# A change to a kernel

A Trainium2 kernel in Tile for eight cores. Each change is traced through the code before it is run; then its result is given, and at the end why.

## The inputs

From the reference program:

~~~python
D_MODEL = 1024
BATCH = 1
SEQ = 256
DEPTH = 2
GRID_W = 64
CTX_LEN = 256
N_MIXERS = 3
N_MOD = 6
EPS = 1e-6
S5_GROUP = 16
S5_GROUPS = D_MODEL // S5_GROUP
S5_STATE = 64
N_DIRS = 2
DT_MIN = 1e-3
DT_MAX = 1e-1
POOL_WINDOWS = (2, 4, 8, 16)
POOL_GROUPS = len(POOL_WINDOWS)
POOL_WIDTH = D_MODEL // POOL_GROUPS
FNET_GROUPS = 4
FNET_WIDTH = D_MODEL // FNET_GROUPS
D_FF = 2816
N_EXPERTS = 8
TOP_K = 2
D_FF_EXPERT = 3584
N_S5_LAYERS = (DEPTH - 1) // N_MIXERS + 1
N_POOL_LAYERS = (DEPTH - 2) // N_MIXERS + 1
N_FNET_LAYERS = (DEPTH - 3) // N_MIXERS + 1
N_DENSE_LAYERS = (DEPTH + 1) // 2
N_MOE_LAYERS = DEPTH // 2
kernel_name = "hybrid_s5_pool_fourier_moe_dit"
~~~

The reference program's inputs, by name, type and shape, before any split over the cores:

~~~text
x: bfloat16 [1, 256, 1024]
c: bfloat16 [1, 1024]
ctx: bfloat16 [1, 256, 1024]
c_ctx: bfloat16 [1024]
ada_w: bfloat16 [2, 1024, 6144]
ada_b: bfloat16 [2, 6144]
norm_mix: bfloat16 [2, 1024]
norm_ffn: bfloat16 [2, 1024]
norm_final: bfloat16 [1024]
s5_lambda_re: bfloat16 [1, 2, 64, 64]
s5_lambda_im: bfloat16 [1, 2, 64, 64]
s5_log_step: bfloat16 [1, 2, 64]
s5_b_re: bfloat16 [1, 2, 64, 64, 16]
s5_b_im: bfloat16 [1, 2, 64, 64, 16]
s5_c_re: bfloat16 [1, 2, 64, 16, 64]
s5_c_im: bfloat16 [1, 2, 64, 16, 64]
s5_d: bfloat16 [1, 1024]
s5_glu_w: bfloat16 [1, 1024, 1024]
s5_glu_b: bfloat16 [1, 1024]
pool_w: bfloat16 [1, 4, 256, 256]
pool_b: bfloat16 [1, 1024]
pool_scale: bfloat16 [1, 1024]
fnet_w: bfloat16 [0, 1024, 1024]
fnet_b: bfloat16 [0, 1024]
ffn_w_gate: bfloat16 [1, 1024, 2816]
ffn_w_up: bfloat16 [1, 1024, 2816]
ffn_w_down: bfloat16 [1, 2816, 1024]
moe_router: bfloat16 [1, 1024, 8]
moe_w_gate: bfloat16 [1, 8, 1024, 3584]
moe_w_up: bfloat16 [1, 8, 1024, 3584]
moe_w_down: bfloat16 [1, 8, 3584, 1024]
~~~

## The kernel

This version passes the check below. Parts that the changes do not touch are left out, as marked.

~~~python
import contextlib
import numpy as np
import ml_dtypes
import concourse.bass as bass
from concourse import mybir
DBG = None
BF = mybir.dt.bfloat16
F32 = mybir.dt.float32
ALU = mybir.AluOpType
ACTF = mybir.ActivationFunctionType
S3 = ("core_a", "core_b", "hbm")
EPS = 1e-6
def input_shard_spec():
    g = (None, None, S3)
    return {
        "s5_lambda_re": g + (None,),
        "s5_lambda_im": g + (None,),
        "s5_log_step": g,
        "s5_b_re": g + (None, None),
        "s5_b_im": g + (None, None),
        "s5_c_re": g + (None, None),
        "s5_c_im": g + (None, None),
# ... lines 23 to 32 left out
def _consts():
    kk = np.tile(np.concatenate([7.0 - np.arange(8), [1.0, 8.0, 0.5], 8.0 * np.arange(64)]), (128, 1))
    kk[64:, 0:8] = np.arange(8)
    f32 = kk.astype(np.float32)
    iota = np.tile(np.arange(256), (128, 1))
    ident = np.eye(128)
# ... lines 39 to 55 left out
    ones = np.ones((128, 128))
# ... lines 57 to 62 left out
def kernel(tc, ins, outs):
    nc = tc.nc
    V, A, PL, T, SP = nc.vector, nc.scalar, nc.gpsimd, nc.tensor, nc.sync
    out = outs[0]
    dep = mybir.DependencyInfo(mybir.DependencyClass.Sync, mybir.DependencyReason.DATA)
    def after(i, m):
        tc.add_manual_dep(i.ins, m.ins.name, dep, reason="pace")
        return i
    def dump(name, ap):
        if DBG is None:
            return
        t = nc.dram_tensor("dbg_" + name, list(ap.shape), ap.dtype, kind="Internal")
        DBG[name] = "dbg_" + name
        SP.dma_start(out=t[:] if len(ap.shape) == 1 else t[:], in_=ap)
    pid_sp = SP.partition_id()
    pid_v = V.partition_id()
# ... lines 79 to 82 left out
    m4_d = nc.inline_tensor(np.ascontiguousarray(np.tile(np.eye(32), (4, 4)).astype(np.float32)), name="cst_m4")
# ... lines 84 to 91 left out
    ):
        def psa(shape=(128, 512), dt=F32):
            return PSA.tile(list(shape), dt, name="pa", tag="pa")
        def psb(shape=(128, 1024), dt=F32):
            return PSB.tile(list(shape), dt, name="pb", tag="pb")
        cur = {"A": 57344, "B": 114688, "G": 43008, "W": 28672}
        def ralloc(reg, shape, dt, name):
            n = int(np.prod(shape[1:])) * (4 if dt == F32 else 2)
            t = R.tile(list(shape), dt, name=name, tag=name, offset=cur[reg])
            cur[reg] += (n + 31) // 32 * 32
            lim = {"A": 114688, "B": 172032, "G": 57344, "W": 43008}[reg]
            assert cur[reg] <= lim, (name, cur[reg])
            return t
        def ct(shape, dt, name, off):
            return C.tile(list(shape), dt, name=name, tag=name, offset=off)
        def pt(shape, dt, name):
            return P.tile(list(shape), dt, name=name, tag=name)
        RB0 = RBP.tile([128, 2048], BF, name="RB0")
        RB1 = RBP.tile([128, 2048], BF, name="RB1")
        adag = RBP.tile([128, 8, 18], F32, name="adag")
        cf = pt([128, 75], F32, "cf")
        cb = pt([128, 1280], BF, "cb")
        kk = cf[:, 0:75]
        iota = cb[:, 1024:1280]
        ident = cb[:, 0:128]
# ... lines 117 to 119 left out
        ones = cb[:, 896:1024]
        es = contextlib.ExitStack()
        cc = es.enter_context(tc.collective(replica_groups=[list(range(8))], shared_outs=[RB0[:], RB1[:], adag[:]], sems=11))
        def ag(dst, src, i, pat, rearr=False):
            kw = {"rearrange": pat} if rearr else {"repeat": pat}
            inc = cc.remote_dma_broadcast_einops(dst, src, remote_sem=cc.sems[i], **kw)
            return cc.wait_inc(cc.sems[i], inc, acquire=[dst])
        ccol = pt([128, 2, 8], BF, "ccol")
        lam = ralloc("G", [8, 2, 128], BF, "lam")
# ... lines 129 to 137 left out
        zer = pt([1, 128], BF, "zer")
# ... lines 139 to 142 left out
        A.dma_start(out=cb[:, 0:128], in_=cb_d[:, 0:128])
# ... lines 144 to 147 left out
        X = ralloc("B", [128, 4, 1024], BF, "X")
# ... lines 149 to 169 left out
        def lawb(l, h):
            SP.dma_start(out=awb[:, l, :, 384 * h : 384 * h + 384], in_=awv[l][:, :, bass.ds(pid_sp * 768 + 384 * h, 384)])
        def lvb(l):
            SP.dma_start(out=vr[41 + 6 * l : 47 + 6 * l], in_=ins["ada_b"][l, bass.ds(pid_sp * 768, 768)].rearrange("(t p) -> t p", p=128))
# ... lines 174 to 191 left out
        poolw = pt([128, 8, 256], BF, "poolw")
# ... lines 193 to 196 left out
        wg, wu, wd = [None] * 4, [None] * 4, [None] * 4
        def load_gu(i, up, qs, m=None):
            wl, src, base, nm = (wu, usrc, 57344, "wu%d") if up else (wg, gsrc, 0, "wg%d")
            if wl[i] is None:
                wl[i] = R.tile([128, 8, 896], BF, name=nm % i, tag=nm % i, offset=base + 14336 * i)
            t = wl[i]
            for a_, b_ in qs:
                d_ = SP.dma_start(out=t[:, a_:b_], in_=src[:, a_:b_, 896 * i : 896 * i + 896])
                if m is not None:
                    after(d_, m)
        FULL = ((0, 4), (4, 8))
        def load_d(p):
            t = R.tile([128, 28, 256], BF, name="wd%d" % p, tag="wd%d" % p, offset=114688 + 14336 * p)
            for a_, b_ in ((0, 14), (14, 28)) if p < 3 else ((0, 14), (14, 21), (21, 28)):
                SP.dma_start(out=t[:, a_:b_], in_=dsrc[:, a_:b_, 256 * p : 256 * p + 256])
            wd[p] = t
        def rsq(dst, src, n, shape, E_=PL):
            E_.tensor_scalar(dst, src, 1.0 / n, EPS, ALU.mult, ALU.add)
            PL.tensor_tensor(dst, dst, mhalf[:].to_broadcast(shape), ALU.pow)
        def warm(n, al=psa):
            wt_ = al()
            for _ in range(n):
                T.matmul(wt_[:, 0:512], ident, cb[:, 0:512], start=True, stop=True)
# ... lines 220 to 222 left out
        osel = pt([128, 2, 32], BF, "osel")
# ... lines 224 to 237 left out
        def small():
            _n[0] += 1
            return sm[:, _n[0] - 1, :]
        step = small()
        A.activation(step, lt[:, 16:24], ACTF.Exp)
        a_, yb = small(), small()
        V.tensor_tensor(a_, lre, step, ALU.mult)
        V.scalar_tensor_tensor(yb, lim, 1.0 / (2 * np.pi), step, ALU.mult, ALU.mult)
        E = ralloc("G", [128, 8, 10], F32, "E")
# ... lines 247 to 249 left out
        A.activation(th, a_, ACTF.Tanh, scale=0.5)
        sct = pt([128, 2, 8], F32, "sct")
        A.activation(sct[:], ccol[:], ACTF.Tanh, scale=0.5)
        MG = 12582912.0
        TPI = 6.283185
# ... lines 255 to 258 left out
        def phase(E_, ph_, pr_, k0, k1):
            n = k1 - k0
            E_.tensor_tensor(ph_[:, 0], yb.unsqueeze(2).to_broadcast([128, 8, n]), kk[:, k0:k1].unsqueeze(1).to_broadcast([128, 8, n]), ALU.mult)
            E_.tensor_scalar(ph_[:, 1], ph_[:, 0], 0.25, None, ALU.add)
            E_.tensor_scalar(pr_[:], ph_[:], MG, -MG, ALU.add, ALU.add)
            E_.tensor_tensor(ph_[:], ph_[:], pr_[:], ALU.subtract)
# ... lines 265 to 273 left out
        nr, t1, t2, t3, t4, l2, kr, ki = [small() for _ in range(8)]
# ... lines 275 to 280 left out
        PW = ralloc("G", [128, 2, 8, 9], F32, "PW")
# ... lines 282 to 319 left out
        def bx(t):
            return t.unsqueeze(2).to_broadcast([128, 8, 8, 16])
# ... lines 322 to 367 left out
        CY = ralloc("B", [128, 2, 8, 8, 16], BF, "CY")
# ... lines 369 to 371 left out
        def cy(E_, n1, n2, i):
            E_.tensor_tensor(n1[:], Px[:, 0, :, rev], bx(C1[:, i]), ALU.mult)
            E_.tensor_tensor(n2[:], Px[:, 1, :, rev], bx(C1[:, 1 - i]), ALU.mult)
            E_.tensor_tensor(CY[:, i], n1[:], n2[:], ALU.add if i == 0 else ALU.subtract)
# ... lines 376 to 388 left out
        U = ct([128, 8, 64], BF, "U", 4096)
# ... lines 390 to 397 left out
        def ada_t(pa_, l, t):
            for k in range(8):
                T.matmul(pa_[:, t : t + 1], awb[:, l, k, 128 * t : 128 * t + 128], scb[:, k : k + 1], start=(k == 0), stop=False)
            c_ = 41 + 6 * l + t
            T.matmul(pa_[:, t : t + 1], vr[:], ident[0:53, c_ : c_ + 1], start=False, stop=True)
        def ada_out(pa_, l):
            i_ = A.activation(adao[:, 6 * l : 6 * l + 6], pa_[:, 0:6], ACTF.Copy)
            ag(adag[:, :, 6 * l : 6 * l + 6], adao[:, 6 * l : 6 * l + 6], 8 * l, "R p f -> S p R f")
            return i_
        K2 = ralloc("W", [128, 2, 128], BF, "K2")
        def k2(d):
            pk = psa((128, 128))
            sl = slice(64 * d, 64 * d + 64)
            for g in range(8):
                o = pk[:, 16 * g : 16 * g + 16]
                T.matmul(o, Bp[sl, 0, g].rearrange("p k h -> p (k h)"), Ct[sl, 0, g], start=(g == 0), stop=False)
                T.matmul(o, Bp[sl, 1, g].rearrange("p k h -> p (k h)"), Ct[sl, 2, g], start=False, stop=(d == 1 and g == 7))
            if d == 0:
                T.matmul(pk[:], csh[:, 352:480], dgd[:], start=False, stop=True)
            return pk
# ... lines 418 to 423 left out
        G = ralloc("A", [128, 2, 8, 64], BF, "G")
        H = [ralloc("W", [128, 8, 32], BF, "H%d" % i) for i in range(2)]
# ... lines 426 to 456 left out
        after(SP.dma_start(out=wfd[:, 0:2], in_=ins["ffn_w_down"][0, 0:256].rearrange("(k p) n -> p k n", p=128)), ai0)
# ... lines 458 to 477 left out
        ada = pt([128, 2, 48], F32, "ada")
        FT = [(0, 128), (128, 128), (256, 96)]
        pYs = [psa((32, 4, 128)) for _ in range(2)]
        pbias = psa((128, 6))
        def bias_mm(i, wt):
            for f, (o, n) in enumerate(FT):
                for k in range(8):
                    T.matmul(pbias[0:n, 3 * i + f : 3 * i + f + 1], wt[:, k, o : o + n], shb[:, 0, k : k + 1], start=(k == 0), stop=(k == 7))
        def pyo(g):
            return pYs[g // 4][:, g % 4, :]
# ... lines 488 to 507 left out
        after(SP.dma_start(out=wfd[0:96, 2], in_=ins["ffn_w_down"][0, 256:352]), zi)
        after(SP.dma_start(out=poolw[:], in_=ins["pool_w"][0].rearrange("g (k p) n -> p (g k) n", p=128)), zi)
        r8 = ralloc("W", [8, 128, 8], BF, "r8")
        after(SP.dma_start(out=r8[:], in_=ins["moe_router"][0].rearrange("(k p) e -> k p e", p=128)), zi)
        after(SP.dma_start(out=cb[:, 1024:1280], in_=cb_d[:, 1024:1280]), zi)
        load_gu(0, False, ((0, 2),), zi)
        wcols = pt([128, 3, 8], F32, "wcols")
        V.scalar_tensor_tensor(wcols[:, 0], ada[:, 0, 32:40], 1.0, vc[:, 8:16], ALU.add, ALU.mult)
        own = pt([128, 2, 6], F32, "own")
        V.tensor_copy(own[:, 0], ada[:, 0, bass.ds(pid_v, 41)][:, ::8])
        gm0h = pt([128, 1], F32, "gm0h")
        V.tensor_scalar(gm0h[:], own[:, 0, 2:3], 0.5, None, ALU.mult)
# ... lines 520 to 523 left out
        def fold(E_, wt, k):
            if E_ is A:
                A.activation(wt[:, k], wt[:, k], ACTF.Copy, scale=wcols[:, 0, k : k + 1])
            else:
                V.tensor_scalar(wt[:, k], wt[:, k], wcols[:, 0, k : k + 1], None, ALU.mult)
        bias_mm(0, wfg)
        bias_mm(1, wfu)
# ... lines 531 to 540 left out
        dgp = ralloc("B", [128, 2, 8, 128], BF, "dgp")
        pg = psa((128, 256))
        for k in range(8):
            T.matmul(pg[:], gluw[:, k, :], zall[:, k, :], start=(k == 0), stop=(k == 7))
        gt = ct([128, 256], BF, "gt", 16896)
        A.activation(gt[:], pg[:], ACTF.Tanh, bias=glubh[:], scale=0.5)
        gq = ct([128, 256], F32, "gq", 15872)
        V.scalar_tensor_tensor(gq[:], gt[:], 1.0, z[:].rearrange("p c t -> p (c t)"), ALU.add, ALU.mult)
        h1b = ct([128, 256], BF, "h1b", 9728)
        hi_ = V.scalar_tensor_tensor(h1b[:], gq[:], gm0h[:], xT[:].rearrange("p c s -> p (c s)"), ALU.mult, ALU.add)
        hall = RB1[:].rearrange("p (r t) -> p r t", r=8)
# ... lines 552 to 559 left out
        A.activation(dum2[:], ident[:, 0:1], ACTF.Sqrt)
        for f, (o, n) in enumerate(FT):
            V.tensor_copy(bcol[0:n, f::3], pbias[0:n, f::3])
        fold(A, wfu, 7)
        h1 = ct([128, 256], F32, "h1", 8704)
        h1l = ct([128, 256], BF, "h1l", 10240)
        V.scalar_tensor_tensor(h1[:], gq[:], gm0h[:], xT[:].rearrange("p c s -> p (c s)"), ALU.mult, ALU.add)
        V.tensor_tensor(h1l[:], h1[:], h1b[:], ALU.subtract)
        dg0 = pt([128, 128], BF, "dg0")
        V.tensor_scalar(dg0[:], ident, own[:, 0, 5:6], None, ALU.mult)
        pr8 = psa((128, 8, 8), BF)
        for e in range(8):
            T.transpose(pr8[:, e], r8[:, :, e], ident[0:8, 0:8])
        V.tensor_copy(r9f[:].rearrange("p k e -> p e k"), pr8[:])
        warm(6)
        sq = ct([128, 8, 256], BF, "sq", 0)
        INV = ct([128, 256], F32, "INV", 14848)
        act = ct([128, 3, 256], BF, "act", 4096)
        V.tensor_tensor(sq[:, 0:5], hall[:, 0:5], hall[:, 0:5], ALU.mult)
        A.activation(sq[:, 5:8], hall[:, 5:8], ACTF.Square)
        p2s = []
        def gu(f, i, p2):
            o, n = FT[f]
            for k in range(8):
                T.matmul(p2[0:n, i, :], (wfg, wfu)[i][:, k, o : o + n], hall[:, k, :], start=(k == 0), stop=(k == 7))
        p0 = psa((128, 2, 256))
        gu(0, 0, p0)
        pss = psa((128, 2))
        for tt in range(2):
            for k in range(8):
                T.matmul(pss[:, tt : tt + 1], sq[:, k, 128 * tt : 128 * tt + 128], ones[:, 0:1], start=(k == 0), stop=(k == 7))
        rs2 = pt([128, 2], F32, "rs2")
        ivf = pt([128, 2], F32, "ivf")
        A.activation(rs2[:], pss[:], ACTF.Sqrt, bias=epsc[:], scale=1.0 / 1024)
        A.activation(dum2[:], gt[:, 0:1], ACTF.Silu)
        V.reciprocal(ivf[:], rs2[:])
        V.tensor_copy(ada[:, 1].rearrange("p (r t) -> p r t", r=8), adag[:, :, 6:12])
        gp = pt([128, 2, 8], F32, "gp")
        V.tensor_tensor(gp[:, 0], ada[:, 1, 16:24], vc[:, 32:40], ALU.mult)
        V.tensor_tensor(gp[:, 1], gp[:, 0], vc[:, 24:32], ALU.mult)
        gpb = pt([128, 2, 8], BF, "gpb")
# ... lines 601 to 605 left out
        gu(0, 1, p0)
        pin = psa((128, 256))
        for tt in range(2):
            T.matmul(pin[:, 128 * tt : 128 * tt + 128], ivf[:, tt : tt + 1].to_broadcast([128, 128]), identf[:], start=True, stop=True)
        V.tensor_copy(INV[:], pin[:])
        p1 = psa((128, 2, 256))
        gu(1, 0, p1)
        gu(1, 1, p1)
        p2 = [psa((128, 1, 256)), psb((128, 1, 256))]
        for i in range(2):
            n = 96
            for k in range(8):
                T.matmul(p2[i][0:n, 0, :], (wfg, wfu)[i][:, k, 256:352], hall[:, k, :], start=(k == 0), stop=(k == 7))
        gus = [C.tile([128, 2, 256], BF, name="gu_%d" % f, tag="gu_%d" % f, offset=(5632, 6656, 18944)[f]) for f in range(3)]
        def e1(f, p_):
            n = FT[f][1]
            V.tensor_tensor(gus[f][0:n], p_[0:n], INV[0:n].unsqueeze(1).to_broadcast([n, 2, 256]), ALU.mult)
            A.activation(gus[f][0:n, 0], gus[f][0:n, 0], ACTF.Silu, bias=bcol[0:n, f : f + 1])
        def e2(f):
            n = FT[f][1]
            V.scalar_tensor_tensor(act[0:n, f], gus[f][0:n, 1], bcol[0:n, 3 + f : 4 + f], gus[f][0:n, 0], ALU.add, ALU.mult)
# ... lines 627 to 629 left out
        V.tensor_tensor(gus[2][0:96, 0], p2[0][0:96, 0], INV[0:96], ALU.mult)
        A.activation(gus[2][0:96, 0], gus[2][0:96, 0], ACTF.Silu, bias=bcol[0:96, 2:3])
        e2(1)
        V.tensor_tensor(gus[2][0:96, 1], p2[1][0:96, 0], INV[0:96], ALU.mult)
        e2(2)
        ffo = ct([128, 8, 256], BF, "ffo", 10752)
        pda = [psa((128, 256)) for _ in range(4)]
        pdb = [psb((128, 2, 512)) for _ in range(2)]
        def down(m, f):
            o, n = FT[f]
            d_ = pda[m][:] if m < 4 else pdb[m // 2 - 2][:, m % 2, 0:256]
            T.matmul(d_, wfd[0:n, f, m * 128 : m * 128 + 128], act[0:n, f], start=(f == 0), stop=(f == 2))
        for m in range(8):
# ... lines 643 to 646 left out
        for m in range(4):
            if m % 2 == 0:
                A.activation(ffo[:, m], pda[m][:], ACTF.Copy)
            else:
                V.tensor_copy(ffo[:, m], pda[m][:])
        V.tensor_copy(ffo[:, 4:6], pdb[0][:, :, 0:256])
        fi_ = A.activation(ffo[:, 6:8], pdb[1][:, :, 0:256], ACTF.Copy)
        par = RB0[:].rearrange("p (r t) -> p r t", r=8)
        ag(par, ffo[:], 3, "R p S f -> S p R f", rearr=True)
        load_gu(2, False, ((4, 8),), fi_)
        load_gu(0, True, ((0, 1),), fi_)
        V.scalar_tensor_tensor(wcols[:, 1], ada[:, 1, 8:16], 1.0, vc[:, 0:8], ALU.add, ALU.mult)
        V.scalar_tensor_tensor(wcols[:, 2], ada[:, 1, 32:40], 1.0, vc[:, 16:24], ALU.add, ALU.mult)
        V.tensor_copy(shb[:, 1], ada[:, 1, 24:32])
        V.tensor_tensor(R9[:], r9f[:], wcols[:, 2].unsqueeze(2).to_broadcast([128, 8, 8]), ALU.mult)
        V.tensor_copy(R9o[:], R9[:, bass.ds(pid_v, 1), :])
        ph2 = psa((128, 2, 128))
        warm(2)
        pr2 = psb((128, 1024))
        for h in range(2):
            T.matmul(pr2[:, 512 * h : 512 * h + 512], ones, dgp[:, 0, 4 * h : 4 * h + 4].rearrange("p k c -> p (k c)"), start=True, stop=True)
        warm(3)
        A.activation(dum2[:], ident[:, 0:1], ACTF.Sqrt)
        def pfold(k):
            g = k // 2
            V.scalar_tensor_tensor(poolw[:, k], poolw[:, k], wcols[:, 1, k : k + 1], pr2[:, 256 * g : 256 * g + 256], ALU.mult, ALU.mult)
        for k in range(6):
            pfold(k)
        warm(3)
        for tt in range(2):
            ts_ = slice(128 * tt, 128 * tt + 128)
            T.matmul(ph2[:, tt], h1b[:, ts_], ident, start=True, stop=False)
            T.matmul(ph2[:, tt], h1l[:, ts_], ident, start=False, stop=False)
            for r in range(8):
                T.matmul(ph2[:, tt], par[:, r, ts_], dg0[:], start=False, stop=(r == 7))
        h2o = ct([128, 2, 128], BF, "h2o", 5632)
        h2i = V.tensor_copy(h2o[:], ph2[:])
        h2 = RB1[:].rearrange("p (t c) -> p t c", t=2)
        ag(RB1[:].rearrange("p (t r c) -> p t r c", t=2, r=8), h2o[:], 4, "R p t f -> S p t R f")
        xb = pt([128, 18], F32, "xb")
        jk = ct([128, 2, 128], BF, "jk", 6656)
        for tt in range(2):
            A.activation(jk[:, tt], ph2[:, tt], ACTF.Square, accum_out=xb[:, tt : tt + 1])
        ph2T = psa((128, 256), BF)
        for tt in range(2):
            T.transpose(ph2T[:, 128 * tt : 128 * tt + 128], h2o[:, tt], ident)
        h2T = ct([128, 256], BF, "h2T", 6144)
        V.tensor_copy(h2T[:], ph2T[:])
        plp = psa((128, 16))
        for tt in range(2):
            T.matmul(plp[:, 8 * tt : 8 * tt + 8], h2T[:, 128 * tt : 128 * tt + 128], R9o[:], start=True, stop=True)
        xbi = V.tensor_copy(xb[:, 2:18], plp[:])
        ag(adag[:], xb[:], 7, "R p f -> S p R f")
        load_gu(0, True, ((1, 4), (4, 8)), xbi)
        for i in range(1, 3):
            load_gu(i, True, FULL, xbi)
        load_gu(3, False, FULL)
        load_gu(3, True, FULL)
        for k in range(6, 8):
            pfold(k)
        pwT = ralloc("B", [128, 16, 128], BF, "pwT")
        for q in range(2):
            pb = psb((128, 8, 128), BF)
            for j in range(8):
                m = 8 * q + j
                g, oc, ic = m // 4, (m // 2) % 2, m % 2
                T.transpose(pb[:, j], poolw[:, 2 * g + ic, 128 * oc : 128 * oc + 128], ident)
            A.activation(pwT[:, 8 * q : 8 * q + 8], pb[:], ACTF.Copy)
        prb = psa((1, 16))
        for k in range(8):
            T.matmul(prb[:, 0:8], shb[:, 1, k : k + 1], r9f[:, k, :], start=(k == 0), stop=(k == 7))
        for k in range(8):
            T.matmul(prb[:, 8:16], gpb[:, 1, k : k + 1], R9[:, k, :], start=(k == 0), stop=(k == 7))
        ppr = psa((128, 8, 8))
        for k in range(8):
            g, ic = k // 2, k % 2
            for oc in range(2):
                T.matmul(ppr[:, k], pwT[:, 4 * g + 2 * oc + ic], R9[:, 2 * g + oc, :], start=(oc == 0), stop=(oc == 1))
        PR9 = pt([128, 2, 8, 8], BF, "PR9")
        V.tensor_copy(PR9[:, 0], ppr[:])
        V.tensor_tensor(PR9[:, 1], ppr[:], PR9[:, 0], ALU.subtract)
        rbr = pt([1, 16], F32, "rbr")
        V.tensor_copy(rbr[:], prb[:])
        rbh = pt([1, 2, 16], BF, "rbh")
        V.tensor_copy(rbh[:, 0], rbr[:])
        V.tensor_tensor(rbh[:, 1], rbr[:], rbh[:, 0], ALU.subtract)
        pmx = [[psa() for _ in range(2)] for _ in range(2)]
        for tt in range(2):
            for hh in range(2):
                T.matmul(pmx[tt][hh][:], ones, dgp[:, 1, 4 * hh : 4 * hh + 4].rearrange("p k c -> p (k c)"), start=True, stop=False)
        for tt in range(2):
            for hh in range(2):
                T.matmul(pmx[tt][hh][:], ident, h2[:, tt, 512 * hh : 512 * hh + 512], start=False, stop=False)
        ssl = pt([128, 18], F32, "ssl")
        V.tensor_reduce(ssl[:], adag[:].rearrange("p r f -> p f r"), mybir.AxisListType.X, ALU.add)
        iv2 = pt([128, 2], F32, "iv2")
        A.activation(iv2[:], ssl[:, 0:2], ACTF.Sqrt, bias=epsc[:], scale=1.0 / 1024)
        V.reciprocal(iv2[:], iv2[:])
        pmw = ct([128, 2, 4, 128], BF, "pmw", 0)
        for tt in range(2):
            V.tensor_scalar(pmw[:, tt], poolm, iv2[:, tt : tt + 1], None, ALU.mult)
        plt_ = ct([128, 8, 256], BF, "plt", 4096)
        for q in range(2):
            pp = [psb((128, 2, 2, 256)) for _ in range(1)][0]
            for qq in range(2):
                for j in range(2):
                    for tt in range(2):
                        c0 = 256 * (2 * q + qq) + 128 * j
                        T.matmul(pp[:, qq, j, 128 * tt : 128 * tt + 128], h2[:, tt, c0 : c0 + 128], pmw[:, tt, 2 * q + qq], start=True, stop=True)
            if q == 0:
                A.activation(plt_[:, 0:4], pp[:].rearrange("p a j t -> p (a j) t"), ACTF.Copy)
            else:
                V.tensor_copy(plt_[:, 4:8], pp[:].rearrange("p a j t -> p (a j) t"))
        lgc = pt([128, 2, 8], F32, "lgc")
        h3 = ct([128, 2, 1024], BF, "h3", 15872)
        ss3 = pt([128, 2, 2], F32, "ss3")
        scr3 = ct([128, 1024], BF, "scr3", 0)
        scr5 = ct([128, 1024], BF, "scr5", 2048)
        for tt in range(2):
            for hh in range(2):
                pm_ = pmx[tt][hh]
                for gg in range(2):
                    g = 2 * hh + gg
                    cs = slice(256 * g, 256 * g + 256)
                    o = pm_[:, 256 * gg : 256 * gg + 256]
                    for kq in range(2):
                        T.matmul(o, plt_[:, 2 * g + kq, 128 * tt : 128 * tt + 128], poolw[:, 2 * g + kq, :], start=False, stop=(gg == 1 and kq == 1))
        prb2 = psb((128, 16))
        for v in range(2):
            T.matmul(prb2[:], ones[0:1, :], rbh[:, v], start=(v == 0), stop=(v == 1))
        rb = pt([128, 16], F32, "rb")
        pl9 = psb((128, 2, 8))
        for t_ in range(2):
            n = 0
            for k in range(8):
                for v in range(2):
                    T.matmul(pl9[:, t_], plt_[:, k, 128 * t_ : 128 * t_ + 128], PR9[:, v, k], start=(n == 0), stop=(n == 15))
                    n += 1
        warm(6, psb)
        c0, c1 = slice(0, 512), slice(512, 1024)
        def sqa(tt, hh):
            cs = (c0, c1)[hh]
            A.activation((scr3, scr5)[tt][:, cs], h3[:, tt, cs], ACTF.Square, accum_out=ss3[:, tt, hh : hh + 1])
        def sqv(tt, hh):
            cs = (c0, c1)[hh]
            V.scalar_tensor_tensor((scr3, scr5)[tt][:, cs], h3[:, tt, cs], 1.0, h3[:, tt, cs], ALU.mult, ALU.mult, accum_out=ss3[:, tt, hh : hh + 1])
        V.tensor_copy(h3[:, 0, c0], pmx[0][0][:])
        A.activation(h3[:, 0, c1], pmx[0][1][:], ACTF.Copy)
        V.tensor_copy(h3[:, 1, c0], pmx[1][0][:])
        sqa(0, 0)
        sqv(0, 1)
        A.activation(h3[:, 1, c1], pmx[1][1][:], ACTF.Copy)
        V.tensor_copy(rb[:], prb2[:])
        sqa(1, 0)
        sqv(1, 1)
        V.tensor_tensor(lgc[:], ssl[:, 2:18].rearrange("p (t e) -> p t e", t=2), rb[:, 8:16].unsqueeze(1).to_broadcast([128, 2, 8]), ALU.add)
        V.tensor_tensor(lgc[:], pl9[:], lgc[:], ALU.add)
        iv3 = pt([128, 2], F32, "iv3")
        V.tensor_tensor(iv3[:], ss3[:, :, 0], ss3[:, :, 1], ALU.add)
        A.activation(iv3[:], iv3[:], ACTF.Sqrt, bias=epsc[:], scale=1.0 / 1024)
        A.activation(dum2[:], gm0h[:], ACTF.Silu)
        V.reciprocal(iv3[:], iv3[:])
        lg = pt([128, 2, 9], F32, "lg")
        for tt in range(2):
            V.scalar_tensor_tensor(lg[:, tt, 0:8], lgc[:, tt], iv3[:, tt : tt + 1], rb[:, 0:8], ALU.mult, ALU.add)
        mx = pt([128, 2, 8], F32, "mx")
        rt = pt([128, 6, 2], F32, "rt")
        selb = pt([128, 2], BF, "selb")
        for tt in range(2):
            V.max(mx[:, tt], lg[:, tt, 0:8])
        V.tensor_copy(lg[:, :, 8:9], lg[:, :, bass.ds(pid_v, 1)])
        le = lg[:, :, 8]
        V.tensor_tensor(selb[:], le, mx[:, :, 1], ALU.is_ge)
        V.tensor_tensor(rt[:, 3], selb[:], iv3[:], ALU.mult)
        ppos = psb((128, 4))
        T.matmul(ppos[:, 0:1], tri, selb[:, 0:1], start=True, stop=True)
        T.matmul(ppos[:, 1:2], tri, selb[:, 1:2], start=True, stop=False)
        T.matmul(ppos[:, 1:2], ones, selb[:, 0:1], start=False, stop=True)
        T.matmul(ppos[:, 2:3], ones, selb[:, 0:1], start=True, stop=False)
        T.matmul(ppos[:, 2:3], ones, selb[:, 1:2], start=False, stop=True)
        warm(2, psb)
        Pi = ct([128, 2, 256], BF, "Pi", 6144)
        Pw = ct([128, 2, 256], BF, "Pw", 7168)
        V.tensor_copy(rt[:, 4], ppos[:, 0:2])
        ni_ = pt([128, 1], mybir.dt.int32, "ni_")
        nf_ = pt([128, 1], F32, "nf_")
        V.tensor_scalar(nf_[:], ppos[:, 2:3], 1.0, None, ALU.max)
        V.tensor_copy(ni_[:], nf_[:])
        n2_ = pt([128, 1], mybir.dt.int32, "n2_")
        n2f = pt([128, 1], F32, "n2f")
        for tt in range(2):
            V.tensor_scalar(Pi[:, tt], iota, rt[:, 4, tt : tt + 1], rt[:, 3, tt : tt + 1], ALU.is_equal, ALU.mult)
        pgs = [psa((128, 2, 256)) for _ in range(4)]
        xs = ct([128, 8, 256], BF, "xs", 0)
        for q in range(4):
            for j in range(2):
                k = 2 * q + j
                for tt in range(2):
                    T.matmul(pgs[q][:, j], h3[:, tt, 128 * k : 128 * k + 128], Pi[:, tt], start=(tt == 0), stop=(tt == 1))
            for j in range(2):
                k = 2 * q + j
                if q % 2 == 0:
                    V.tensor_scalar(xs[:, k], pgs[q][:, j], wcols[:, 2, k : k + 1], ada[:, 1, 24 + k : 25 + k], ALU.mult, ALU.add)
                else:
                    A.activation(xs[:, k], pgs[q][:, j], ACTF.Identity, scale=wcols[:, 2, k : k + 1], bias=ada[:, 1, 24 + k : 25 + k])
        V.tensor_scalar(n2f[:], nf_[:], 128.5, 255.0, ALU.is_gt, ALU.mult)
        V.tensor_scalar(n2f[:], n2f[:], 1.0, None, ALU.add)
        V.tensor_copy(n2_[:], n2f[:])
        V.tensor_tensor(rt[:, 1], mx[:, :, 0], mx[:, :, 1], ALU.add)
        V.scalar_tensor_tensor(rt[:, 1], rt[:, 1], -0.5, le, ALU.mult, ALU.add)
        A.activation(rt[:, 2], rt[:, 1], ACTF.Tanh)
        V.tensor_scalar(rt[:, 2], rt[:, 2], 0.5, 0.5, ALU.mult, ALU.add)
        V.tensor_tensor(rt[:, 2], rt[:, 2], selb[:], ALU.mult)
        for tt in range(2):
            V.tensor_scalar(Pw[:, tt], iota, rt[:, 4, tt : tt + 1], rt[:, 2, tt : tt + 1], ALU.is_equal, ALU.mult)
        nreg = T.value_load(ni_[0:1, 0:1], min_val=1, max_val=256)
        sr1 = T.shape_register(0)
        T.move_shape([sr1], [[(1, nreg)]])
        sr2 = T.shape_register(1)
        def dmm2(o, l, r_, **kw):
            return T.matmul(o.shape_from_register(sr2), l, r_.shape_from_register(sr2), **kw)
        def dmm(o, l, r_, **kw):
            i_ = T.matmul(o.shape_from_register(sr1), l, r_.shape_from_register(sr1), **kw)
            return i_
        for p in range(4):
            load_d(p)
        pwt = poolw[:, 0:2]
        h3o = poolw[:, 2]
        am = ct([128, 28, 256], BF, "am", 4096)
        for b in range(14):
            pgt, put = pgs[2 * (b % 2)], pgs[2 * (b % 2) + 1]
            for pp_, wl in ((pgt, wg), (put, wu)):
                for j in range(2):
                    f = 2 * b + j
                    for k in range(8):
                        dmm(pp_[:, j], wl[f // 7][:, k, 128 * (f % 7) : 128 * (f % 7) + 128], xs[:, k], start=(k == 0), stop=(k == 7))
            if b == 0:
                ppw = psb((128, 2, 256), BF)
                for sl_ in range(2):
                    for tt in range(2):
                        T.transpose(ppw[:, sl_, 128 * tt : 128 * tt + 128], Pw[:, tt, 128 * sl_ : 128 * sl_ + 128], ident)
                pres = psb((128, 2, 128))
                for q in range(4):
                    for tt in range(2):
                        T.matmul(pres[32 * q : 32 * q + 32].rearrange("p a b -> p (a b)"), osel[:, tt], h3[:, tt, 256 * q : 256 * q + 256], start=(tt == 0), stop=(tt == 1))
            A.activation(am[:, 2 * b : 2 * b + 2], pgt[:], ACTF.Silu)
            V.tensor_tensor(am[:, 2 * b : 2 * b + 2], am[:, 2 * b : 2 * b + 2], put[:], ALU.mult)
            if b == 13:
                nreg2 = T.value_load(n2_[0:1, 0:1], min_val=1, max_val=256)
                T.move_shape([sr2], [[(1, nreg2)]])
                A.activation(dum2[:], ident[:, 0:1], ACTF.Sqrt)
            if b == 0:
                V.tensor_copy(pwt[:], ppw[:])
                V.tensor_copy(h3o[:], pres[:].rearrange("p a b -> p (a b)"))
        nf4 = R.tile([128, 256], BF, name="nf4", tag="nf4", offset=57344)
        for q in range(4):
            SP.dma_start(out=nf4[32 * q : 32 * q + 32], in_=ins["norm_final"][256 * q : 256 * q + 256].partition_broadcast(32))
        m4 = R.tile([128, 128], F32, name="m4", tag="m4", offset=57856)
        SP.dma_start(out=m4[:], in_=m4_d[:])
        mo = R.tile([128, 8, 2, 3, 32], BF, name="mo", tag="mo", offset=0)
        mob = R.tile([128, 8, 2, 32], BF, name="mob", tag="mob", offset=3072)
        yT = R.tile([128, 8, 256], BF, name="yT", tag="yT", offset=4096)
        yb_ = R.tile([128, 8, 2, 128], BF, name="yb", tag="yb", offset=8192)
        def fin_a(m):
            src, sc = pgs[m % 4][:, 0], ada[:, 1, 40 + m : 41 + m]
            if m % 2 == 0:
                V.tensor_scalar(yT[:, m], src, sc, None, ALU.mult)
            else:
                A.activation(yT[:, m], src, ACTF.Copy, scale=sc)
            tp = psb((128, 2, 128), BF)
            for sl_ in range(2):
                T.transpose(tp[:, sl_], yT[:, m, 128 * sl_ : 128 * sl_ + 128], ident)
            if m % 2 == 0:
                A.activation(yb_[:, m], tp[:], ACTF.Copy)
            else:
                V.tensor_copy(yb_[:, m], tp[:])
        def fin_b(m):
            po = psb((128, 256))
            T.matmul(po[:], yb_[:, m, 0], pwt[:, 0], start=True, stop=False)
            dmm2(po[:], yb_[:, m, 1], pwt[:, 1], start=False, stop=True)
            ov = mo[:, :, m % 2, m // 2, :] if m < 6 else mob[:, :, m % 2, :]
            iv_ = po[:].rearrange("p (s f) -> p s f", s=8)
            if m % 2 == 0:
                V.tensor_copy(ov, iv_)
            else:
                A.activation(ov, iv_, ACTF.Copy)
        def dn(m, f):
            q, j = m // 2, m % 2
            dmm(pgs[m % 4][:, 0], wd[q][:, f, 128 * j : 128 * j + 128], am[:, f], start=(f == 0), stop=(f == 27))
        for m in range(6):
            for f in range(28):
                dn(m, f)
                if m > 0 and f == 15:
                    fin_a(m - 1)
                if m > 0 and f == 27:
                    fin_b(m - 1)
        for f in range(14):
# ... lines 944 to 951 left out
        for f0 in (14, 21):
            for m in (6, 7):
                for f in range(f0, f0 + 7):
                    dn(m, f)
                if f0 == 21 and m == 7:
                    fin_a(6)
        fin_a(7)
# ... lines 959 to 961 left out
        inc5 = cc.remote_dma_broadcast_einops(rb5, mob[:].rearrange("p s h f -> p s (h f)"), remote_sem=cc.sems[9], rearrange="R p S f -> S p R f")
        ph4 = psa((128, 256))
        for h in range(2):
            o = ph4[0:96, 128 * h : 128 * h + 128]
            T.matmul(o, ident[:, 0:96], h3o[:, 128 * h : 128 * h + 128], start=True, stop=False)
            for r in range(8):
                T.matmul(o, mpa[:, r, h, :], ident, start=False, stop=(r == 7))
        warm(6)
        cc.wait_inc(cc.sems[9], inc5, acquire=[rb5])
        for h in range(2):
            o = ph4[96:128, 128 * h : 128 * h + 128]
            T.matmul(o, ident[:, 96:128], h3o[:, 128 * h : 128 * h + 128], start=True, stop=False)
            for r in range(8):
                T.matmul(o, mpb[:, r, h, :], ident, start=False, stop=(r == 7))
        scr4 = R.tile([128, 256], BF, name="scr4", tag="scr4", offset=58368)
        h4o = R.tile([128, 256], BF, name="h4o", tag="h4o", offset=58880)
        ss4 = pt([128, 2], F32, "ss4")
        A.activation(scr4[:], ph4[:], ACTF.Square, accum_out=ss4[:, 0:1])
        psf = psa((128, 1))
        T.matmul(psf[:], m4[:], ss4[:, 0:1], start=True, stop=True)
        iv4 = pt([128, 1], F32, "iv4")
        A.activation(iv4[:], psf[:], ACTF.Sqrt, bias=epsc[:], scale=1.0 / 1024)
        V.reciprocal(iv4[:], iv4[:])
        V.scalar_tensor_tensor(h4o[:], ph4[:], iv4[:], nf4[:], ALU.mult, ALU.mult)
        fins = [RB1[64 * i : 64 * i + 64].rearrange("p (r c) -> p r c", r=8) for i in range(2)]
        inc6 = [cc.remote_dma_broadcast_einops(fins[i], h4o[64 * i : 64 * i + 64], remote_sem=cc.sems[(6, 10)[i]], repeat="R p f -> S p R f") for i in range(2)]
        for i in range(2):
            cc.wait_inc(cc.sems[(6, 10)[i]], inc6[i], acquire=[fins[i]])
            for j in range(2):
                q = 2 * i + j
                (SP if j == 0 else A).dma_start(out=out[0, :, 256 * q : 256 * q + 256].rearrange("(r t) c -> t r c", t=32), in_=fins[i][32 * j : 32 * j + 32])
        ms.close()
        es.close()
~~~

## The check

Each version is built for the chip and then run in the instruction-level simulator with its race detector on. The run must end, and the outputs must be finite and agree with the reference within bounds. A version can fail by a data race, a semaphore race, a deadlock, NaN or inf, wrong values, a read of memory that it has not written, or a refusal by the build. The simulator fills memory that was never written with NaN and refuses most reads of bytes that still belong to an earlier tile. Tile gives a tile its slot at its first write; tiles of one tag take their slots in the order in which the code first writes them, while other ready work may be reordered; a deadlock over slots is found when the kernel is built. The race detector takes semaphore waits and drains, with what follows from them, as order. Queue order serves between TensorE's matmuls and transposes, except in the row-tile case below; on another engine it does not order a compute instruction's write after an earlier compute instruction's read, whatever the distance. It also counts as data races, when nothing orders them, two engines on one PSUM bank and 32-partition quadrant, reads included; two matmuls from different row tiles of one tiling mode into one bank and quadrant; and two Pool instructions in which different Q7 cores both read or both write the same 16 partitions, the cores being counted from each operand's start partition. A wait on an engine's compute instruction covers its earlier compute instructions. Most reads of SBUF or PSUM bytes last written under another tensor's name are refused, padding included.

## Change 1, to the kernel above

~~~diff
--- before.py
+++ after.py
@@ -670,7 +670,7 @@
         def pfold(k):
             g = k // 2
             V.scalar_tensor_tensor(poolw[:, k], poolw[:, k], wcols[:, 1, k : k + 1], pr2[:, 256 * g : 256 * g + 256], ALU.mult, ALU.mult)
-        for k in range(6):
+        for k in range(8):
             pfold(k)
         warm(3)
         for tt in range(2):
@@ -679,6 +679,14 @@
             T.matmul(ph2[:, tt], h1l[:, ts_], ident, start=False, stop=False)
             for r in range(8):
                 T.matmul(ph2[:, tt], par[:, r, ts_], dg0[:], start=False, stop=(r == 7))
+        pwT = ralloc("B", [128, 16, 128], BF, "pwT")
+        def pw_t(q):
+            pb = psb((128, 8, 128), BF)
+            for j in range(8):
+                m = 8 * q + j
+                g, oc, ic = m // 4, (m // 2) % 2, m % 2
+                T.transpose(pb[:, j], poolw[:, 2 * g + ic, 128 * oc : 128 * oc + 128], ident)
+            A.activation(pwT[:, 8 * q : 8 * q + 8], pb[:], ACTF.Copy)
         h2o = ct([128, 2, 128], BF, "h2o", 5632)
         h2i = V.tensor_copy(h2o[:], ph2[:])
         h2 = RB1[:].rearrange("p (t c) -> p t c", t=2)
@@ -687,6 +695,7 @@
         jk = ct([128, 2, 128], BF, "jk", 6656)
         for tt in range(2):
             A.activation(jk[:, tt], ph2[:, tt], ACTF.Square, accum_out=xb[:, tt : tt + 1])
+        pw_t(0)
         ph2T = psa((128, 256), BF)
         for tt in range(2):
             T.transpose(ph2T[:, 128 * tt : 128 * tt + 128], h2o[:, tt], ident)
@@ -702,16 +711,7 @@
             load_gu(i, True, FULL, xbi)
         load_gu(3, False, FULL)
         load_gu(3, True, FULL)
-        for k in range(6, 8):
-            pfold(k)
-        pwT = ralloc("B", [128, 16, 128], BF, "pwT")
-        for q in range(2):
-            pb = psb((128, 8, 128), BF)
-            for j in range(8):
-                m = 8 * q + j
-                g, oc, ic = m // 4, (m // 2) % 2, m % 2
-                T.transpose(pb[:, j], poolw[:, 2 * g + ic, 128 * oc : 128 * oc + 128], ident)
-            A.activation(pwT[:, 8 * q : 8 * q + 8], pb[:], ACTF.Copy)
+        pw_t(1)
         prb = psa((1, 16))
         for k in range(8):
             T.matmul(prb[:, 0:8], shb[:, 1, k : k + 1], r9f[:, k, :], start=(k == 0), stop=(k == 7))
@@ -746,17 +746,20 @@
         for tt in range(2):
             V.tensor_scalar(pmw[:, tt], poolm, iv2[:, tt : tt + 1], None, ALU.mult)
         plt_ = ct([128, 8, 256], BF, "plt", 4096)
-        for q in range(2):
-            pp = [psb((128, 2, 2, 256)) for _ in range(1)][0]
-            for qq in range(2):
-                for j in range(2):
-                    for tt in range(2):
-                        c0 = 256 * (2 * q + qq) + 128 * j
-                        T.matmul(pp[:, qq, j, 128 * tt : 128 * tt + 128], h2[:, tt, c0 : c0 + 128], pmw[:, tt, 2 * q + qq], start=True, stop=True)
-            if q == 0:
-                A.activation(plt_[:, 0:4], pp[:].rearrange("p a j t -> p (a j) t"), ACTF.Copy)
+        pps = [psb((128, 2, 2, 256)) for _ in range(2)]
+        for q in range(4):
+            pp = pps[q % 2][:, q // 2]
+            for j in range(2):
+                for tt in range(2):
+                    T.matmul(pp[:, j, 128 * tt : 128 * tt + 128], h2[:, tt, 256 * q + 128 * j : 256 * q + 128 * j + 128], pmw[:, tt, q], start=True, stop=True)
+        for q in range(4):
+            pp = pps[q % 2][:, q // 2]
+            if q % 2 == 0:
+                A.activation(plt_[:, 2 * q : 2 * q + 2], pp, ACTF.Copy)
             else:
-                V.tensor_copy(plt_[:, 4:8], pp[:].rearrange("p a j t -> p (a j) t"))
+                V.tensor_copy(plt_[:, 2 * q : 2 * q + 2], pp)
+        pwt = poolw[:, 0:2]
+        h3o = poolw[:, 2]
         lgc = pt([128, 2, 8], F32, "lgc")
         h3 = ct([128, 2, 1024], BF, "h3", 15872)
         ss3 = pt([128, 2, 2], F32, "ss3")
@@ -771,18 +774,18 @@
                     o = pm_[:, 256 * gg : 256 * gg + 256]
                     for kq in range(2):
                         T.matmul(o, plt_[:, 2 * g + kq, 128 * tt : 128 * tt + 128], poolw[:, 2 * g + kq, :], start=False, stop=(gg == 1 and kq == 1))
-        prb2 = psb((128, 16))
+        px_ = psb((128, 1024))
+        prb2 = px_[:, 0:16]
         for v in range(2):
-            T.matmul(prb2[:], ones[0:1, :], rbh[:, v], start=(v == 0), stop=(v == 1))
+            T.matmul(prb2, ones[0:1, :], rbh[:, v], start=(v == 0), stop=(v == 1))
         rb = pt([128, 16], F32, "rb")
-        pl9 = psb((128, 2, 8))
+        pl9 = px_[:, 16:32].rearrange("p (t e) -> p t e", t=2)
         for t_ in range(2):
             n = 0
             for k in range(8):
                 for v in range(2):
                     T.matmul(pl9[:, t_], plt_[:, k, 128 * t_ : 128 * t_ + 128], PR9[:, v, k], start=(n == 0), stop=(n == 15))
                     n += 1
-        warm(6, psb)
         c0, c1 = slice(0, 512), slice(512, 1024)
         def sqa(tt, hh):
             cs = (c0, c1)[hh]
@@ -796,16 +799,21 @@
         sqa(0, 0)
         sqv(0, 1)
         A.activation(h3[:, 1, c1], pmx[1][1][:], ACTF.Copy)
-        V.tensor_copy(rb[:], prb2[:])
+        V.tensor_copy(rb[:], prb2)
         sqa(1, 0)
         sqv(1, 1)
+        pres = px_[:, 512:768]
+        for q in range(4):
+            for tt in range(2):
+                T.matmul(pres[32 * q : 32 * q + 32], osel[:, tt], h3[:, tt, 256 * q : 256 * q + 256], start=(tt == 0), stop=(tt == 1))
         V.tensor_tensor(lgc[:], ssl[:, 2:18].rearrange("p (t e) -> p t e", t=2), rb[:, 8:16].unsqueeze(1).to_broadcast([128, 2, 8]), ALU.add)
-        V.tensor_tensor(lgc[:], pl9[:], lgc[:], ALU.add)
+        V.tensor_tensor(lgc[:], pl9, lgc[:], ALU.add)
         iv3 = pt([128, 2], F32, "iv3")
         V.tensor_tensor(iv3[:], ss3[:, :, 0], ss3[:, :, 1], ALU.add)
         A.activation(iv3[:], iv3[:], ACTF.Sqrt, bias=epsc[:], scale=1.0 / 1024)
         A.activation(dum2[:], gm0h[:], ACTF.Silu)
         V.reciprocal(iv3[:], iv3[:])
+        A.activation(h3o[:], pres, ACTF.Copy)
         lg = pt([128, 2, 9], F32, "lg")
         for tt in range(2):
             V.scalar_tensor_tensor(lg[:, tt, 0:8], lgc[:, tt], iv3[:, tt : tt + 1], rb[:, 0:8], ALU.mult, ALU.add)
@@ -814,51 +822,28 @@
         selb = pt([128, 2], BF, "selb")
         for tt in range(2):
             V.max(mx[:, tt], lg[:, tt, 0:8])
-        V.tensor_copy(lg[:, :, 8:9], lg[:, :, bass.ds(pid_v, 1)])
-        le = lg[:, :, 8]
+        le = lg[:, :, bass.ds(pid_v, 1)].rearrange("p t o -> p (t o)")
         V.tensor_tensor(selb[:], le, mx[:, :, 1], ALU.is_ge)
         V.tensor_tensor(rt[:, 3], selb[:], iv3[:], ALU.mult)
-        ppos = psb((128, 4))
+        ppos = px_[:, 32:36]
+        pgq = [psb((128, 4, 256))]
+        for h in range(2):
+            T.matmul(pgq[0][:, 2 * h : 2 * h + 2].rearrange("p j t -> p (j t)"), zer[:], cb[0:1, 0:512], start=True, stop=True)
         T.matmul(ppos[:, 0:1], tri, selb[:, 0:1], start=True, stop=True)
         T.matmul(ppos[:, 1:2], tri, selb[:, 1:2], start=True, stop=False)
         T.matmul(ppos[:, 1:2], ones, selb[:, 0:1], start=False, stop=True)
         T.matmul(ppos[:, 2:3], ones, selb[:, 0:1], start=True, stop=False)
         T.matmul(ppos[:, 2:3], ones, selb[:, 1:2], start=False, stop=True)
-        warm(2, psb)
         Pi = ct([128, 2, 256], BF, "Pi", 6144)
-        Pw = ct([128, 2, 256], BF, "Pw", 7168)
-        V.tensor_copy(rt[:, 4], ppos[:, 0:2])
+        Pw = ct([128, 2, 256], BF, "Pw", 18944)
         ni_ = pt([128, 1], mybir.dt.int32, "ni_")
         nf_ = pt([128, 1], F32, "nf_")
-        V.tensor_scalar(nf_[:], ppos[:, 2:3], 1.0, None, ALU.max)
-        V.tensor_copy(ni_[:], nf_[:])
+        V.tensor_scalar(ni_[:], ppos[:, 2:3], 1.0, None, ALU.max)
+        V.tensor_copy(rt[:, 4], ppos[:, 0:2])
         n2_ = pt([128, 1], mybir.dt.int32, "n2_")
         n2f = pt([128, 1], F32, "n2f")
         for tt in range(2):
             V.tensor_scalar(Pi[:, tt], iota, rt[:, 4, tt : tt + 1], rt[:, 3, tt : tt + 1], ALU.is_equal, ALU.mult)
-        pgs = [psa((128, 2, 256)) for _ in range(4)]
-        xs = ct([128, 8, 256], BF, "xs", 0)
-        for q in range(4):
-            for j in range(2):
-                k = 2 * q + j
-                for tt in range(2):
-                    T.matmul(pgs[q][:, j], h3[:, tt, 128 * k : 128 * k + 128], Pi[:, tt], start=(tt == 0), stop=(tt == 1))
-            for j in range(2):
-                k = 2 * q + j
-                if q % 2 == 0:
-                    V.tensor_scalar(xs[:, k], pgs[q][:, j], wcols[:, 2, k : k + 1], ada[:, 1, 24 + k : 25 + k], ALU.mult, ALU.add)
-                else:
-                    A.activation(xs[:, k], pgs[q][:, j], ACTF.Identity, scale=wcols[:, 2, k : k + 1], bias=ada[:, 1, 24 + k : 25 + k])
-        V.tensor_scalar(n2f[:], nf_[:], 128.5, 255.0, ALU.is_gt, ALU.mult)
-        V.tensor_scalar(n2f[:], n2f[:], 1.0, None, ALU.add)
-        V.tensor_copy(n2_[:], n2f[:])
-        V.tensor_tensor(rt[:, 1], mx[:, :, 0], mx[:, :, 1], ALU.add)
-        V.scalar_tensor_tensor(rt[:, 1], rt[:, 1], -0.5, le, ALU.mult, ALU.add)
-        A.activation(rt[:, 2], rt[:, 1], ACTF.Tanh)
-        V.tensor_scalar(rt[:, 2], rt[:, 2], 0.5, 0.5, ALU.mult, ALU.add)
-        V.tensor_tensor(rt[:, 2], rt[:, 2], selb[:], ALU.mult)
-        for tt in range(2):
-            V.tensor_scalar(Pw[:, tt], iota, rt[:, 4, tt : tt + 1], rt[:, 2, tt : tt + 1], ALU.is_equal, ALU.mult)
         nreg = T.value_load(ni_[0:1, 0:1], min_val=1, max_val=256)
         sr1 = T.shape_register(0)
         T.move_shape([sr1], [[(1, nreg)]])
@@ -868,36 +853,63 @@
         def dmm(o, l, r_, **kw):
             i_ = T.matmul(o.shape_from_register(sr1), l, r_.shape_from_register(sr1), **kw)
             return i_
+        xs = ct([128, 8, 256], BF, "xs", 0)
+        pgq.append(psb((128, 4, 256)))
+        for c in range(2):
+            for j in range(4):
+                k = 4 * c + j
+                for tt in range(2):
+                    (dmm if c == 0 else T.matmul)(pgq[c][:, j], h3[:, tt, 128 * k : 128 * k + 128], Pi[:, tt], start=(tt == 0), stop=(tt == 1))
+        for j in range(4):
+            V.tensor_scalar(xs[:, j], pgq[0][:, j], wcols[:, 2, j : j + 1], ada[:, 1, 24 + j : 25 + j], ALU.mult, ALU.add)
+            k = 4 + j
+            A.activation(xs[:, k], pgq[1][:, j], ACTF.Identity, scale=wcols[:, 2, k : k + 1], bias=ada[:, 1, 24 + k : 25 + k])
+        V.tensor_copy(nf_[:], ni_[:])
+        V.tensor_scalar(n2f[:], nf_[:], 128.5, 255.0, ALU.is_gt, ALU.mult)
+        V.tensor_scalar(n2f[:], n2f[:], 1.0, None, ALU.add)
+        V.tensor_copy(n2_[:], n2f[:])
+        V.tensor_tensor(rt[:, 1], mx[:, :, 0], mx[:, :, 1], ALU.add)
+        V.scalar_tensor_tensor(rt[:, 1], rt[:, 1], -0.5, le, ALU.mult, ALU.add)
+        A.activation(rt[:, 2], rt[:, 1], ACTF.Tanh)
+        V.tensor_scalar(rt[:, 2], rt[:, 2], 0.5, 0.5, ALU.mult, ALU.add)
+        V.tensor_tensor(rt[:, 2], rt[:, 2], selb[:], ALU.mult)
+        for tt in range(2):
+            V.tensor_scalar(Pw[:, tt], iota, rt[:, 4, tt : tt + 1], rt[:, 2, tt : tt + 1], ALU.is_equal, ALU.mult)
         for p in range(4):
             load_d(p)
-        pwt = poolw[:, 0:2]
-        h3o = poolw[:, 2]
         am = ct([128, 28, 256], BF, "am", 4096)
+        pgs = [pmx[a_][b_][:].rearrange("p (j t) -> p j t", j=2) for a_ in range(2) for b_ in range(2)]
+        order = [0, 4, 1, 5, 2, 6, 3, 7]
+        for ki, k in enumerate(order):
+            for b in range(2):
+                for h, wl in enumerate((wg, wu)):
+                    for j in range(2):
+                        f = 2 * b + j
+                        dmm(pgs[2 * b + h][:, j], wl[0][:, k, 128 * f : 128 * f + 128], xs[:, k], start=(ki == 0 and j == 0), stop=(ki == 7 and j == 1))
         for b in range(14):
-            pgt, put = pgs[2 * (b % 2)], pgs[2 * (b % 2) + 1]
-            for pp_, wl in ((pgt, wg), (put, wu)):
-                for j in range(2):
-                    f = 2 * b + j
-                    for k in range(8):
-                        dmm(pp_[:, j], wl[f // 7][:, k, 128 * (f % 7) : 128 * (f % 7) + 128], xs[:, k], start=(k == 0), stop=(k == 7))
-            if b == 0:
+            if b == 2:
+                pgt, put = pgq[0][:, 0:2], pgq[0][:, 2:4]
+            else:
+                pgt, put = pgs[2 * (b % 2)], pgs[2 * (b % 2) + 1]
+            if b > 1:
+                for pp_, wl in ((pgt, wg), (put, wu)):
+                    for j in range(2):
+                        f = 2 * b + j
+                        for k in range(8):
+                            dmm(pp_[:, j], wl[f // 7][:, k, 128 * (f % 7) : 128 * (f % 7) + 128], xs[:, k], start=(k == 0), stop=(k == 7))
+            A.activation(am[:, 2 * b : 2 * b + 2], pgt, ACTF.Silu)
+            V.tensor_tensor(am[:, 2 * b : 2 * b + 2], am[:, 2 * b : 2 * b + 2], put, ALU.mult)
+            if b == 3:
                 ppw = psb((128, 2, 256), BF)
                 for sl_ in range(2):
                     for tt in range(2):
                         T.transpose(ppw[:, sl_, 128 * tt : 128 * tt + 128], Pw[:, tt, 128 * sl_ : 128 * sl_ + 128], ident)
-                pres = psb((128, 2, 128))
-                for q in range(4):
-                    for tt in range(2):
-                        T.matmul(pres[32 * q : 32 * q + 32].rearrange("p a b -> p (a b)"), osel[:, tt], h3[:, tt, 256 * q : 256 * q + 256], start=(tt == 0), stop=(tt == 1))
-            A.activation(am[:, 2 * b : 2 * b + 2], pgt[:], ACTF.Silu)
-            V.tensor_tensor(am[:, 2 * b : 2 * b + 2], am[:, 2 * b : 2 * b + 2], put[:], ALU.mult)
             if b == 13:
                 nreg2 = T.value_load(n2_[0:1, 0:1], min_val=1, max_val=256)
                 T.move_shape([sr2], [[(1, nreg2)]])
                 A.activation(dum2[:], ident[:, 0:1], ACTF.Sqrt)
-            if b == 0:
+            if b == 3:
                 V.tensor_copy(pwt[:], ppw[:])
-                V.tensor_copy(h3o[:], pres[:].rearrange("p a b -> p (a b)"))
         nf4 = R.tile([128, 256], BF, name="nf4", tag="nf4", offset=57344)
         for q in range(4):
             SP.dma_start(out=nf4[32 * q : 32 * q + 32], in_=ins["norm_final"][256 * q : 256 * q + 256].partition_broadcast(32))
@@ -909,14 +921,14 @@
         yb_ = R.tile([128, 8, 2, 128], BF, name="yb", tag="yb", offset=8192)
         def fin_a(m):
             src, sc = pgs[m % 4][:, 0], ada[:, 1, 40 + m : 41 + m]
-            if m % 2 == 0:
+            if m in (0, 2, 4, 7):
                 V.tensor_scalar(yT[:, m], src, sc, None, ALU.mult)
             else:
                 A.activation(yT[:, m], src, ACTF.Copy, scale=sc)
             tp = psb((128, 2, 128), BF)
             for sl_ in range(2):
                 T.transpose(tp[:, sl_], yT[:, m, 128 * sl_ : 128 * sl_ + 128], ident)
-            if m % 2 == 0:
+            if m in (0, 2, 4, 6):
                 A.activation(yb_[:, m], tp[:], ACTF.Copy)
             else:
                 V.tensor_copy(yb_[:, m], tp[:])
@@ -926,7 +938,7 @@
             dmm2(po[:], yb_[:, m, 1], pwt[:, 1], start=False, stop=True)
             ov = mo[:, :, m % 2, m // 2, :] if m < 6 else mob[:, :, m % 2, :]
             iv_ = po[:].rearrange("p (s f) -> p s f", s=8)
-            if m % 2 == 0:
+            if m in (0, 2, 4, 7):
                 V.tensor_copy(ov, iv_)
             else:
                 A.activation(ov, iv_, ACTF.Copy)
@@ -966,7 +978,6 @@
             T.matmul(o, ident[:, 0:96], h3o[:, 128 * h : 128 * h + 128], start=True, stop=False)
             for r in range(8):
                 T.matmul(o, mpa[:, r, h, :], ident, start=False, stop=(r == 7))
-        warm(6)
         cc.wait_inc(cc.sems[9], inc5, acquire=[rb5])
         for h in range(2):
             o = ph4[96:128, 128 * h : 128 * h + 128]
~~~

### Trace

1. Hunks in order.
- `pfold` runs k=0..7 at once (poolw, pr2).
- `pwT` and `pw_t(q)` are defined earlier; `pw_t(0)` follows the jk squares, `pw_t(1)` follows the weight loads (tag pb).
- The pool product uses two pb tiles, `pps`, over four q; `pwt` and `h3o` are named earlier.
- prb2, pl9, ppos and pres become slices of one pb tile, `px_`; two warms go.
- `h3o` is written by ScalarE from pres, before routing ends.
- `le` becomes a dynamic slice; lg column 8 is no longer written.
- `pgq[0]` is zeroed through `zer`; `ni_` comes directly from ppos; Pw moves to 18944.
- The gather goes to pgq[0] (register shape) and pgq[1] (full); `pgs` become views of pmx.
- Expert blocks 0 and 1 run k-outer; b=2 uses pgq[0]; ppw moves to b=3.
- Tail engine choices change; a `warm(6)` goes.

2. pfold and pw_t. `pfold(6)` and `pfold(7)` read pr2 columns 768..1023, written by the h=1 matmul. `pw_t(0)` has m=0..7, so g=0,1 and poolw rows 0..3; `pw_t(1)` reads rows 4..7. All eight are folded earlier in code. pwT comes from the bump cursor of region B, with no other printed ralloc from B between the old and new places, so its offset is unchanged. Its two halves are both written before `ppr` reads them.

3. Slots of pb. The code holds two pb tiles at once (`pdb`) of two banks, and four pa tiles (`pda`) of one bank, which make eight banks. First writes run pr2, pb(0), pb(1), pps[0], pps[1], px_, pgq[0], pgq[1], ppw, then tp/po. Does any need a third live tile? pb(1) needs pr2 released, and its readers, the folds, are earlier. px_ needs a pps tile, whose readers are the plt copies. pgq[0] takes the other pps. pgq[1] needs px_ gone: its last readers are the h3o activation and the V reads of ppos, none of which waits for pgq[1]. ppw takes a slot after the xs reads of pgq[1]. Every wait points backwards, so no cycle appears.

4. Slots of pa. Four pmx tiles fill the tag, and pgs add none. Is a pa tile asked for while they live? Between pmx and `ph4` every printed allocation is psb, and `warm(6, psb)` is gone. Lines 944 to 951 and 959 to 961 are left out, but the diff does not touch them and the old pgs took the four slots too. `ph4` follows the last reader, `fin_a(7)`.

5. Pool product. q=0,2 use pps[0] banks 0 and 1, drained by ScalarE; q=1,3 use pps[1], drained by VectorE. For q=3, c0 = 768+128j and `pmw[:, tt, 3]`, to plt_ rows 6:8: the same mapping as old q=1, qq=1. Each engine has its own tile, so no bank is shared between the two drains.

6. px_ bank 0 holds columns 0:16, 16:32 and 32:36; pres at 512:768 is in bank 1. The Trainium skill's PSUM page says a first_mm clears bits over the bank, not data, so open groups are the danger. prb2 ends before pl9 starts, pl9's two groups run in turn, and the ppos groups too. Completed data stay. Can VectorE read rb while TensorE writes pl9 in that bank? The pl9 writes precede the read in code and Tile orders same-bank pairs of one tensor; ppos comes after selb, which depends on those reads. prb2 has K=1 and pl9 K=128, which are not different row tiles of one tiling mode. pres writes four column strips with K=128, and ScalarE reads it in a bank that VectorE does not touch.

7. h3o = poolw row 2. The pool matmuls and pwT transposes read that row first; pmx feeds h3, which feeds pres, so the write follows these reads by data. No later writer touches row 2, as pwt is rows 0:2. Shapes are [128,256] on both sides.

8. SBUF overlaps in bytes. h3 is 15872..19968. Pw at 18944..19968 lies over h3[:,1,512:1024]. Is h3 still wanted when Pw is written? Its readers are the squares, pres (moved up) and the gather (c=0 and c=1), all above the Pw writes; Tile makes Pw's first write wait for the overlapping tile's readers. am is 4096..18432, ending below Pw, so Pw survives until the ppw transposes at b=3. am covers Pi and part of h3, both finished. xs at 0..4096 covers scr3/scr5 and pmw, all used earlier. Leaving Pw at 7168 would have been destroyed by am at b=0; the move closes that.

9. Routing scalars. `le` is read by VectorE only, the engine of pid_v; lg columns 0:8 are written. With element count 1 the merged axis is two elements at step 9, the shape of mx[:,:,1]. `ni_` is an int32 conversion of max(count,1), exact for counts up to 256; nf_ is written from ni_ before n2f reads it. SBUF int32 output from a PSUM fp32 input is one PSUM operand, which is legal.

10. Columns beyond nreg. Say nreg=70. pgq[0] is written in full by zer × cb (M=128, N=512 per bank, two banks); zer's fill is in a left-out line. dmm writes 70 columns, the rest hold the zer product, and xs reads all 256 written columns. pgq[1] is full, since c=1 uses plain `T.matmul`, and Pi has zero columns there. In pgs, columns 70..255 keep pmx values under the same tile's name: written and finite. So am holds finite values there. dn uses only 70 columns, and fin_a reads 256 finite ones. Do these leak? yb_ rows at or above the count meet pwt rows whose Pw weights are zero: selected tokens have positions below the count, and unselected ones weight 0. A finite value times zero gives zero.

11. k-outer blocks. Each pgs bank holds j=0 and j=1 groups open together. At ki=0, j=0 starts and clears the bank; j=1 finds clear bits and overwrites; ki=1..7 add. That is the first idiom of the skill's PSUM page, with disjoint columns. order names each k once; f=0..3 stays in wl[0]. b=2 runs j=0 completely and then j=1 in pgq[0], gate in bank 0 and up in bank 1. b=3 reuses pgs[2], pgs[3] after b=1's reads. b=13 again ends on pgs[2], pgs[3].

12. ppw at b=3: Pw is complete, and pwt is written long before `fin_b(0)`. Is poolw row 0 or 1 still read? The pool matmuls were done before h3. In the tail, m=6 goes to ScalarE and m=7 to VectorE, each writing its own mob half; the removed warm carried no wait.

13. No fault was found. The riskiest access is the full read of register-shaped PSUM in pgs and pgq[0], closed by pmx being written whole under the same name and by the zer matmuls; next is Pw over h3, closed by pres and the gather preceding it. Remaining doubt lies in the rearranged dynamic `le` and in unseen lines. The forecast is a pass.

Verdict before the run: it passes the check (chance of passing: 83 in 100).

### Result

The version passed the check.

## Why change 1 passed

A near version deadlocked:

~~~text
concourse.bass_interp.DeadlockException: Deadlock detected!
Tile am_1335 (needed by I-1404, InstActivation from kernel.py::897) is waiting for a slot of tag 'am' (without tag= or offset=, a tile's tag is its name) of pool 'C' (bufs=1); live tiles on the bytes of that tag's free slots: Pw_1263.
Tile nf4_1836 (needed by I-1837, InstDMACopy from kernel.py::912) is waiting for a slot of tag 'nf4' (without tag= or offset=, a tile's tag is its name) of pool 'R' (bufs=1); live tiles on the bytes of that tag's free slots: wu0_972.
If tiles on the same bytes must be live at the same time, give one of them other bytes, for example with offset= or a larger ring window.
[cut]
~~~

From that version to this one (the hunks that bear on the fault; 7 others are left out):

~~~diff
--- before.py
+++ after.py
@@ -832,5 +836,5 @@
         T.matmul(ppos[:, 2:3], ones, selb[:, 1:2], start=False, stop=True)
         Pi = ct([128, 2, 256], BF, "Pi", 6144)
-        Pw = ct([128, 2, 256], BF, "Pw", 7168)
+        Pw = ct([128, 2, 256], BF, "Pw", 18944)
         ni_ = pt([128, 1], mybir.dt.int32, "ni_")
         nf_ = pt([128, 1], F32, "nf_")
~~~

The easiest place to break was `Pw`, because its last reader moved. The four `ppw` transposes that read `Pw` now sit at `b == 3`, while `am` is first written by `A.activation(am[:, 2 * b : 2 * b + 2], pgt, ACTF.Silu)` at b = 0.

`am` occupies 4096 + 28·256·2, that is 4096 to 18432. With `"Pw", 7168`, `Pw` lies inside that range at 7168 to 8192. The message names this pair: `am_1335` waits for bytes on which `Pw_1263` is live. `Pw` is freed only by transposes that come after the `am` writes of b = 0 to 3 in the code, and `nf4` behind `wu0` is likely downstream. The rule, from the message, is that a tile gets no slot while a live tile holds its bytes.

The line `Pw = ct([128, 2, 256], BF, "Pw", 18944)` ends it: 18944 to 19968 lies above `am`. Those bytes are `h3[:, 1, 512:1024]`, whose last readers, `pres` and the gather, precede the `Pw` writes in the code.

In the kernel before the change, `Pw` stood at 7168 too. There the transposes ran in the b = 0 trip before the first `am` write, so `Pw` could be freed. The other differing hunks were not run alone.

On a chip. No chip run of this version is shown, and a pass in the simulator leaves that open.

The trace in hindsight. The forecast was right. Step 8 decided it: it summed `am`, `h3` and `Pw` in bytes and found the readers of `h3` ahead of the `Pw` writes. One sentence there is false: "Leaving Pw at 7168 would have been destroyed by am at b=0". Tile would not let `am` overwrite a live `Pw`; the near run shows `am` waiting and the build deadlocking. Step 7 also claims too much: data puts the `h3o` write after the pool matmuls, but the `pwT` transposes feed `ppr` and `pl9`, not `pres`, so for their reads of row 2 the order comes from Tile's tracking of a write after a read. Step 4 leaned on unprinted lines for pa allocations, and step 10 on the unprinted fill of `zer`. The pass settles, for the simulator, step 13's doubts about the dynamic `le` and the unseen lines.

To carry over. When a tile's last read is moved past the first write of a tile placed at overlapping fixed offsets, add up both byte ranges: Tile holds the later tile back, so an overlap can end in a slot deadlock at build time rather than overwritten data.
